# A change to a kernel

A Trainium2 kernel in Tile. Each change is traced through the code before it is run; then its result is given, and at the end why.

## The inputs

From the reference program:

~~~python
D_MODEL = 1024
BATCH = 1
SEQ = 512
DEPTH = 1
CHUNK = 64
Q_BLOCK = 128
EPS = 1e-6
D_MIX = D_MODEL
M_HEADS = 4
M_WIDTH = D_MIX // 2
M_HEAD_DIM = M_WIDTH // M_HEADS
CONV_WIDTH = 4
A_HEADS = 4
A_WIDTH = D_MIX - M_WIDTH
A_HEAD_DIM = A_WIDTH // A_HEADS
A_QK_DIM = A_HEAD_DIM // 2
IN_SIZES = (2 * M_WIDTH, M_WIDTH, M_WIDTH, M_HEADS, M_HEADS, A_WIDTH, A_WIDTH, A_WIDTH)
IN_COLS = sum(IN_SIZES)
IN_SPLITS = tuple(int(s) for s in np.cumsum(IN_SIZES)[:-1])
N_GROUPS = 4
EXPERTS_PER_GROUP = 8
N_EXPERTS = N_GROUPS * EXPERTS_PER_GROUP
TOP_K = 2
D_EXPERT = D_MODEL // 2
MOE_BLOCK = 256
PLE_DIM = 256
MIX_WIDTH = D_MODEL
POOL_WIDTH = MIX_WIDTH // 2
POOL_WINDOWS = (2, 4, 8, 16)
N_POOL_GROUPS = len(POOL_WINDOWS)
POOL_GROUP = POOL_WIDTH // N_POOL_GROUPS
HEAD_DIM = 64
ATTN_WIDTH = MIX_WIDTH - POOL_WIDTH
N_Q_HEADS = ATTN_WIDTH // HEAD_DIM
N_KV_HEADS = 2
GQA_GROUP = N_Q_HEADS // N_KV_HEADS
KV_WIDTH = N_KV_HEADS * HEAD_DIM
WINDOW = 128
BLOCK = 128
def setup_inputs(seed=0):
    out = dict(first_inputs(seed))
    for name, value in second_inputs(seed + 1).items():
        if name != "x":
            out[name + "_2"] = value
    return out
def setup_inputs(seed=0):
    import zlib
    import numpy as np
    out = dict(_drawn_inputs(seed))
    spreads = {}
    factors = {'norm1_w': 2.843,
     'b_igate': 64.0,
     'conv_b': 4.494,
     'm_norm_w': 3.349,
     'q_norm_w': 5.755,
     'k_norm_w': 4.75,
     'lambda_q1': 5.272,
     'a_norm_w': 3.881,
     'norm2_w': 3.847,
     'b_group': 6.177,
     'b_expert': 4.472,
     'attn_sinks_2': 200.0,
     'ln1_b_2': 2.889,
     'ln2_b_2': 3.154,
     'b_ple_gate_2': 8.0}
    for name, (base, spread) in spreads.items():
        noise = np.random.default_rng([zlib.crc32(name.encode()), seed]).standard_normal(out[name].shape)
        drawn = base * np.exp(spread * noise) if base else spread * noise
        out[name] = __import__('jax').numpy.asarray(drawn.astype(out[name].dtype))
    for name, factor in factors.items():
        out[name] = (out[name] * factor).astype(out[name].dtype)
    return out
~~~

## The kernel

This version passes the check below. Parts that the changes do not touch are left out, as marked.

~~~python
# ... lines 1 to 5 stand in the diff
from concourse._compat import with_exitstack
F32 = mybir.dt.float32
F32R = mybir.dt.float32r
BF16 = mybir.dt.bfloat16
I32 = mybir.dt.int32
U32 = mybir.dt.uint32
AF = mybir.ActivationFunctionType
ALU = mybir.AluOpType
AX = mybir.AxisListType
PSUM = bass.MemoryType.PSUM
S, D = 512, 1024
NT = 4
# ... lines 18 to 23 left out
def hybrid_moe_block(ctx: ExitStack, tc: tile.TileContext, A, out):
    nc = tc.nc
    V, P, T, G = nc.vector, nc.scalar, nc.tensor, nc.gpsimd
    def bcast(ap, n, offset=0):
        return bass.AP(tensor=ap.tensor, offset=ap.offset + offset, ap=[[0, 128], [1, n]])
    const = ctx.enter_context(tc.tile_pool(name="const", bufs=1))
    small = ctx.enter_context(tc.tile_pool(name="small", bufs=4))
    big = ctx.enter_context(tc.tile_pool(name="big", bufs=3))
    psp = ctx.enter_context(tc.tile_pool(name="psp", bufs=2, space=PSUM))
    slots = ctx.enter_context(tc.tile_pool(name="slots", bufs=1, side="right"))
    NSLOT = 11
    RO = (10, 0, 1, 13, 14, 11, 12, 2, 4, 3, 5, 6, 7, 8, 9)
    def slot(i, dt=F32):
        if i >= 13:
            return mp.tile([128, 2048], dt, name=f"slot{i}", tag="zz" if i == 13 else "yy", bufs=1)
        if i >= NSLOT:
            return prt.tile([128, 2048], dt, name=f"slot{i}", tag=f"s{i}", bufs=1)
        return slots.tile([128, 2048 if 6 <= i < 10 else WB], dt, name=f"slot{i}", tag=f"s{i}")
    cur = {"raw": (0, 1), "hi": (2, 3), "lo": (4, 5), "n": 0}
    NPS = {"mm": 3, "sc": 2, "pt": 2, "po": 1}
    def bank(tag, shape=(128, 512)):
        return psp.tile(list(shape), F32, name=f"ps_{tag}", tag=tag, bufs=NPS[tag])
    def big_tile(shape, dt, name):
        return big.tile(shape, dt, name=name, tag="b16", bufs=3)
    def wload(parts, nk, n):
# ... lines 49 to 51 left out
        for src, c, *ks in parts:
            if ks:
                nc.sync.dma_start(rv[:, ks[0]:ks[1]], src)
            else:
                nc.sync.dma_start(rv[:, :, o:o + c], src)
                o += c
        return rv
    def wsplit(rv, nk, n, by_head=False, dst=None, eng=None):
# ... lines 60 to 63 left out
        for h in range(2):
# ... lines 65 to 69 left out
            P.activation(h_, r_, AF.Copy)
            (eng or V).tensor_tensor(l_, r_, h_.bitcast(F32), op=ALU.subtract)
        return hv, lv
    def wblock(parts, nk=8, n=256, **kw):
        return wsplit(wload(parts, nk, n), nk, n, **kw)
    def mm3(ps, lh, ll, rh, rl, first=True, last=True):
        seq = list(zip(lh, rh)) + list(zip(lh, rl)) + list(zip(ll, rh))
        for i, (a, b) in enumerate(seq):
            T.matmul(ps, a, b, start=first and i == 0, stop=last and i == len(seq) - 1)
    def rsqrt(dst, xh, n):
        t = small.tile([128, n], I32, name=f"rsi{n}")
        V.tensor_scalar(t, xh.bitcast(I32), 1, None, op0=ALU.logical_shift_right)
# ... lines 82 to 84 left out
        for it in range(3):
# ... lines 86 to 90 left out
            V.scalar_tensor_tensor(dst if it == 2 else y, a, 1.5, y, op0=ALU.subtract, op1=ALU.mult, reverse0=True)
    def run_all(*gens):
        gens = [iter(g) for g in gens]
        while gens:
            gens = [g for g in gens if next(g, StopIteration) is not StopIteration]
    x_in = A["x"].rearrange("o (t p) d -> p (o t) d", p=128)
    w_in = A["w_in"].rearrange("o (k p) n -> p (o k) n", p=128)
    es1 = ExitStack()
    pA = es1.enter_context(tc.tile_pool(name="pA", bufs=1))
    esx = ExitStack()
    px = esx.enter_context(tc.tile_pool(name="px", bufs=2))
    xts = []
    n1 = px.tile([1, D], F32, name="n1", bufs=1)
    nc.scalar.dma_start(n1, A["norm1_w"])
    def wi(c0, n):
        return [(w_in[:, :, c0:c0 + n], n)]
    C_MV, C_MO, C_G, C_AQ, C_AK, C_AV = 1024, 1536, 2048, 2056, 2568, 3080
    for t in range(NT):
        xt = px.tile([128, D], F32, name="xt", bufs=4)
# ... lines 110 to 116 left out
    ones = const.tile([128, 128], F32)
    V.memset(ones, 1.0)
    warm = bank("po")
    for _ in range(N_WARM):
        T.matmul(warm[:, :128], ones, ones, start=True, stop=True)
    n1row = [bank("sc"), bank("sc")]
    for j in range(2):
        T.matmul(n1row[j], ones[0:1], n1[:, 512 * j:512 * j + 512], start=True, stop=True)
    jp = pA.tile([128, 128], I32)
    G.iota(jp, pattern=[[1, 128]], base=0, channel_multiplier=-1)
    ident = const.tile([128, 128], F32)
    V.tensor_scalar(ident, jp, 0.0, None, op0=ALU.is_equal)
# ... lines 129 to 136 left out
    def turn(src, t, dh, dl, nch=8, c0=0):
        for j in range(0, nch, 4):
            pt = bank("pt", (128, 4, 128))
            for c in range(4):
                T.transpose(pt[:, c], src[:, (j + c) * 128:(j + c + 1) * 128], ident)
            ts = slice(t * 128, (t + 1) * 128)
            P.activation(dh[:, c0 + j:c0 + j + 4, ts], pt, AF.Copy)
            V.tensor_tensor(dl[:, c0 + j:c0 + j + 4, ts], pt, dh.bitcast(F32)[:, c0 + j:c0 + j + 4, ts], op=ALU.subtract)
    for t in range(NT):
        xn = px.tile([128, D], F32, name="xn", bufs=4)
        ss = small.tile([128, 1], F32, name="ss")
        P.activation(xn, xts[t], AF.Square, accum_out=ss)
        rs = small.tile([128, 1], F32, name="rs")
        rsqrt(rs, half_ms(ss, D, EPS), 1)
# ... lines 151 to 157 left out
    wk = es1.enter_context(tc.tile_pool(name="wk", bufs=2, reuse_waits="tile"))
    tri_incl = pA.tile([128, 128], F32)
    V.tensor_scalar(tri_incl, jp, 0.0, None, op0=ALU.is_ge)
    tri_strict = const.tile([128, 128], F32)
    V.tensor_scalar(tri_strict, jp, 0.0, None, op0=ALU.is_gt)
# ... lines 163 to 188 left out
    for i, nm in enumerate(("lambda_q1", "lambda_k1", "lambda_q2", "lambda_k2")):
# ... lines 190 to 193 left out
    def tok_proj(w, t, ncol, c0=0):
        hi, lo = w
        ps = bank("mm")
        ts = slice(t * 128, (t + 1) * 128)
        mm3(ps[:, :ncol], [hTh[:, k, ts] for k in range(8)], [hTl[:, k, ts] for k in range(8)],
            [hi[:, k, c0:c0 + ncol] for k in range(8)], [lo[:, k, c0:c0 + ncol] for k in range(8)])
        return ps
    def feat_proj(w, c0):
        hi, lo = w
        ps = bank("mm")
        mm3(ps, [hi[:, k, c0:c0 + 128] for k in range(8)], [lo[:, k, c0:c0 + 128] for k in range(8)],
# ... lines 205 to 222 left out
    def qk_units(c0, b, is_k, blk=None):
        blk = blk or wblock(wi(c0 + 256 * b, 256))
        qn = []
        for t in range(NT):
# ... lines 227 to 230 left out
            P.activation(q, ps[:, :256].rearrange("p (g d) -> p g d", g=4), AF.Copy)
# ... lines 232 to 240 left out
        for h in range(2):
            hd = 2 * b + h
            pt = bank("pt", (128, 4, 128))
# ... lines 244 to 253 left out
    def copy_units(c0, b, dst):
        blk = wblock(wi(c0 + 256 * b, 256), eng=G)
        for t in range(NT):
            ps = tok_proj(blk, t, 256)
            dst(t, b, ps[:, :256])
            yield
    def av_dst(t, b, ps):
        P.activation(av[:, t, 256 * b:256 * b + 256], ps, AF.Copy)
    def mv_dst(t, b, ps):
        P.activation(mv1[:, t, 2 * b:2 * b + 2, :128], ps.rearrange("p (h d) -> p h d", h=2), AF.Copy)
    def mo_units(b):
        n = 256 if b == 0 else 264
        blk = wblock(wi(C_MO + 256 * b, n), n=n)
        for t in range(NT):
            ps = tok_proj(blk, t, n)
            th = wk.tile([128, 256], F32, name="sq")
            P.activation(th, ps[:, :256], AF.Tanh, scale=0.5)
# ... lines 271 to 273 left out
            yield
    def diff_units(h):
        po = bank("po", (128, NT, 128))
        r0s = small.tile([128, NT], F32, name="r0s")
        for t in range(NT):
# ... lines 279 to 283 left out
            scs = [bank("sc"), bank("sc")]
            for c in range(2):
                cs = slice(64 * c, 64 * c + 64)
                T.matmul(scs[c][:, :L], aqT[h][cs, ts], akT[h][cs, :L], start=True, stop=True)
            for c in range(2):
                sc = scs[c]
                V.memset(sc[0:64, L - 64:L], -BIG)
                V.tensor_reduce(nm[:, c:c + 1], sc[:, :L], axis=AX.X, op=ALU.max, negate=True)
                pc = wk.tile([128, S], F32, name=f"p{c}")
                P.activation(pc[:, :L], sc[:, :L], AF.Exp, bias=nm[:, c:c + 1], accum_out=sm[:, c:c + 1])
                p.append(pc)
            yield
# ... lines 296 to 301 left out
            pt = bank("pt", (128, 4, 128))
            for j in range(t + 1):
                T.transpose(pt[:, j], p[0][:, j * 128:(j + 1) * 128], ident)
            aT = wk.tile([128, 4, 128], F32, name="aT")
            P.activation(aT[:, :t + 1], pt[:, :t + 1], AF.Copy)
            for j in range(t + 1):
                T.matmul(po[:, t], aT[:, j], av[:, j, h * 128:(h + 1) * 128], start=j == 0, stop=j == t)
        norm_turn(po, r0s, anc, EPS, 4 + h)
        yield
    def norm_turn(o, f, wcol, eps, chunk):
        ss = small.tile([128, NT], F32, name="qss")
        for t in range(NT):
            sq = wk.tile([128, 128], F32, name="nsq", bufs=1)
            P.activation(sq, o[:, t], AF.Square, scale=f[:, t:t + 1] if f is not None else 1.0, accum_out=ss[:, t:t + 1])
# ... lines 316 to 321 left out
        pt = bank("pt", (128, 4, 128))
        on = wk.tile([128, NT, 128], F32, name="on", bufs=1)
        for t in range(NT):
            P.activation(on[:, t], o[:, t], AF.Copy, scale=rs[:, t:t + 1])
            T.transpose(pt[:, t], on[:, t], ident)
        ptf = pt.rearrange("p a b -> p (a b)")
        hmTh[chunk] = hm_slab(chunk, 0)
        hmTl[chunk] = hm_slab(chunk, 1)
        P.activation(hmTh[chunk], ptf, AF.Copy, scale=wcol)
        V.scalar_tensor_tensor(hmTl[chunk], ptf, wcol, hmTh[chunk].bitcast(F32), op0=ALU.mult, op1=ALU.subtract)
# ... lines 332 to 334 left out
    def gates():
# ... lines 336 to 339 left out
        P.activation(gt[:, 1], gt[:, 0], AF.Exp, scale=-1.0)
        P.activation(gt[:, 2], gt[:, 1], AF.Ln, bias=1.0)
        V.tensor_scalar(gt[:, 3], gf, 0.0, None, op0=ALU.min)
        V.tensor_tensor(gt[:, 3], gt[:, 3], gt[:, 2], op=ALU.subtract)
        pF = bank("sc", (128, NT, 4))
        T.matmul(pF, tri_incl, gt[:, 3], start=True, stop=False, skip_group_check=True)
        for j in range(NT - 1):
            T.matmul(pF[:, j + 1:], ones, gt[:, 3, j:j + 1].to_broadcast([128, NT - 1 - j, 4]),
                     start=False, stop=j == NT - 2, skip_group_check=True)
        V.tensor_tensor(gcol, gi, pF, op=ALU.subtract)
        V.tensor_copy(gt[:, 4], pF)
        pg = bank("sc", (4, 512))
        for t in range(NT):
            T.transpose(pg[:, t * 128:(t + 1) * 128], gcol[:, t], ident)
# ... lines 354 to 356 left out
        V.tensor_tensor_scan(Mrow, grow, grow, 0.0, op0=ALU.max, op1=ALU.max)
# ... lines 358 to 360 left out
        pM = bank("sc", (128, NT, 4))
        for t in range(NT):
            T.transpose(pM[:, t], Mrow[:, t * 128:(t + 1) * 128], ident[:4, :4])
        V.tensor_tensor(gt[:, 5], gt[:, 4], pM, op=ALU.add)
        P.activation(em, gt[:, 5], AF.Exp, scale=-1.0)
    mqk = {}
    def mlstm_proj_units(h):
        blk = wblock([(w_in[:, :, h * 128:(h + 1) * 128], 128), (w_in[:, :, 512 + h * 128:512 + (h + 1) * 128], 128)])
        for i in range(2):
# ... lines 370 to 372 left out
            P.activation(y, ps, AF.Identity, bias=col("conv_b", ch), scale=col("conv_w", 3 * 8 + ch))
# ... lines 374 to 378 left out
            P.activation(th, y, AF.Tanh, scale=0.5)
            V.scalar_tensor_tensor(y, th, 1.0, y, op0=ALU.add, op1=ALU.mult)
            mqk[h, i] = y
            yield
    def mlstm_units(h):
# ... lines 384 to 390 left out
        for j in range(NT):
            n = S - 128 * j
            d = wk.tile([128, n], F32, name=f"D{j}", bufs=1)
# ... lines 394 to 396 left out
            ps = bank("sc")
            T.matmul(ps[:, :n], k[:, 128 * j:128 * (j + 1)], q[:, 128 * j:], start=True, stop=True)
            V.scalar_tensor_tensor(d, ps[:, :n], 0.25 * 128.0 ** -0.5, d, op0=ALU.mult, op1=ALU.mult)
            PT.append(d)
            yield
        o = wk.tile([128, NT, 128], F32, name="oh")
        for t in range(NT):
            pn = bank("pt", (128, 129))
            for j in range(t + 1):
                T.matmul(pn, PT[j][:, (t - j) * 128:(t - j + 1) * 128], mv1[:, j, h], start=j == 0, stop=j == t)
# ... lines 407 to 413 left out
            if t % 2:
                yield
        norm_turn(o, None, col("m_norm_w"), 4 * EPS, h)
        yield
    aq0 = qk_units(C_AQ, 0, False, blk0)
    next(aq0)
    pc0 = bank("pt")
    T.transpose(pc0[:, :r], vrow[:r], ident[:r, :r])
# ... lines 422 to 424 left out
    for _ in range(3):
        next(aq0)
    ak0 = qk_units(C_AK, 0, True, wsplit(raw1, 8, 256, eng=G))
    next(ak0), next(ak0), next(ak0)
    for _ in aq0:
        pass
    next(ak0)
    av0 = copy_units(C_AV, 0, av_dst)
    next(av0), next(av0), next(av0)
# ... lines 434 to 445 left out
    V.scalar_tensor_tensor(neglam, lx[:, 1:2], LAMBDA_INIT, lx[:, 0:1], op0=ALU.subtract, op1=ALU.subtract)
# ... lines 447 to 460 left out
    x1 = big_tile([128, NT, D], F32, "x1")
    def wo_tile(w, ws, ks, t, c0, n):
        ps = bank("mm")
        ts = slice(t * 128, (t + 1) * 128)
        mm3(ps[:, :n], [hmTh[k][:, ts] for k in ks], [hmTl[k][:, ts] for k in ks],
            [w[0][:, i, ws:ws + n] for i in range(len(ks))], [w[1][:, i, ws:ws + n] for i in range(len(ks))])
        xs = x1[:, t, c0:c0 + n]
        V.tensor_tensor(xs, ps[:, :n], xs, op=ALU.add)
    def woA_units():
        for b in range(4):
            w = wblock([(w_out[:, 4:8, 256 * b:256 * b + 256], 256, 0, 4), (w_out[:, 0:2, 256 * b:256 * b + 256], 256, 4, 6)],
                       nk=6, n=256)
            for t in range(NT):
                wo_tile(w, 0, (4, 5, 6, 7, 0, 1), t, 256 * b, 256)
                yield
    run_all(mlstm_units(2), mlstm_proj_units(3))
    G.dma_start(x1, x_in)
    run_all(mlstm_units(3), woA_units())
    woB = wblock([(w_out[:, 2:4], D)], nk=2, n=D)
    es1.close()
    wg_d = A["w_gate"].rearrange("o e (p k) n -> (o e) p k n", p=128)
# ... lines 482 to 488 stand in the diff
    for s in [s for g in GROUPS for s in g]:
        set_start[s] = len(chunk_src)
        for m in range(3):
            for kh in range(2):
# ... lines 493 to 509 stand in the diff
    ring_used = [0]
# ... lines 511 to 524 stand in the diff
    es3 = ExitStack()
    mp = es3.enter_context(tc.tile_pool(name="mp", bufs=2, reuse_waits="tile"))
    h2l = big_tile([128, NT, D], F32R, "h2l")
    h2h = big_tile([128, NT, D], F32R, "h2h")
    def x_tile():
        return mp.tile([128, 2048], F32, name="xT", tag="xT", bufs=1)
    wr = prt.tile([128, 8, 36], F32, name="wr")
    G.dma_start(wr[:, :, 0:4], A["w_group"].rearrange("o (k p) n -> p (o k) n", p=128))
    G.dma_start(wr[:, :, 4:36], A["w_expert"].rearrange("o (k p) n -> p (o k) n", p=128))
    n2p = prt.tile([128, 8], F32, name="n2p")
    G.dma_start(n2p, A["norm2_w"].rearrange("o (p k) -> p (o k)", p=128))
    rb = prt.tile([128, 36], F32, name="rb")
    G.dma_start(rb[:, 0:4], bcast(A["b_group"], 4))
    G.dma_start(rb[:, 4:36], bcast(A["b_expert"], 32))
    pin = prt.tile([128, NT, 256], F32, name="pin")
    G.dma_start(pin, A["p_2"].rearrange("a b (t p) c -> p (a b t) c", p=128))
    praw = prt.tile([128, 2, D], F32, name="praw")
    G.dma_start(praw, A["w_ple_2"].rearrange("o (k p) n -> p (o k) n", p=128))
    for k in range(8):
        V.tensor_scalar(wr[:, k], wr[:, k], col("norm2_w", k), None, op0=ALU.mult)
    xi = x_tile().bitcast(I32)
    ioti = xi[:, :256]
# ... lines 547 to 552 stand in the diff
    G.tensor_copy(iog, iogi)
    lg = prt.tile([128, NT, 40], F32, name="lg")
    G.memset(lg, -3.0e38)
    g8 = prt.tile([128, NT, 8], F32, name="g8")
    e8 = prt.tile([128, NT, 8], F32, name="e8")
    ef = prt.tile([128, NT, 2], F32, name="ef")
    oh = prt.tile([128, NT, 2, 32], F32, name="oh_e")
    tot = prt.tile([128, NT, 32], F32, name="tot")
    rk = prt.tile([128, NT, 2], F32, name="rk")
    slotn = prt.tile([128, NT, 2], F32, name="slotn")
    wt = prt.tile([128, NT, 2], F32, name="wt")
    def one_hot(oh_, sl, t, n):
        o = oh_[:, t, :n]
        V.tensor_scalar(o, io256[:, :n], sl[:, t, 0:1], None, op0=ALU.is_equal)
        V.scalar_tensor_tensor(o, io256[:, :n], sl[:, t, 1:2], o.bitcast(F32), op0=ALU.is_equal, op1=ALU.add)
    def group_hot():
        return prt.tile([128, NT, 256], F32R, name="ohp", bufs=1)
    rss, pls = {}, {}
    def route_a(t):
# ... lines 572 to 576 left out
        for j in range(2):
            pt = bank("pt", (128, 4, 128))
            for c in range(4):
                T.transpose(pt[:, c], xr[:, (4 * j + c) * 128:(4 * j + c + 1) * 128], ident)
            P.activation(hT[:, 4 * j:4 * j + 4], pt, AF.Copy)
# ... lines 582 to 584 left out
        rsqrt(rs, half_ms(ss, D, EPS), 1)
        pl = bank("sc", (128, 36))
        for k in range(8):
            T.matmul(pl, hT[:, k], wr[:, k], start=k == 0, stop=k == 7)
        rss[t], pls[t] = rs, pl
    def route_b(t):
# ... lines 591 to 605 left out
        V.tensor_tensor(oh[:, t], io256[:, None, :32].to_broadcast([128, 2, 32]),
                        ef[:, t, :, None].to_broadcast([128, 2, 32]), op=ALU.is_equal)
        V.tensor_tensor(tot[:, t], oh[:, t, 0], oh[:, t, 1], op=ALU.add)
        pc = bank("sc", (128, 32))
        for j in range(t + 1):
            T.matmul(pc, tri_strict if j == t else ones, tot[:, j], start=j == 0, stop=j == t)
        oj = small.tile([128, 2, 32], F32, name="oj", bufs=1)
        V.tensor_tensor(oj, oh[:, t], pc[:, None, :].to_broadcast([128, 2, 32]), op=ALU.mult)
# ... lines 614 to 618 left out
        V.tensor_tensor(slotn[:, t], near, far, op=ALU.add)
        one_hot(hot0, slotn, t, 256)
    def route_c(t):
        xr, rs = x1[:, t].rearrange("q (p k) -> q k p", k=8), rss[t]
        P.activation(h2h[:, t].rearrange("q (k p) -> q k p", k=8), xr, AF.Copy, scale=rs)
        P.activation(h2.rearrange("q (k p) -> q k p", k=8), xr, AF.Copy, scale=rs)
        G.tensor_tensor(h2l[:, t], h2, h2h.bitcast(F32)[:, t], op=ALU.subtract)
    hot0 = group_hot()
    xb = x_tile()
    hT, h2 = xb[:, :1024].rearrange("p (k s) -> p k s", k=8), xb[:, 1024:]
# ... lines 629 to 635 left out
    def evict_x(xT, j, ps, nb, n):
        if (j // nb) % 2:
            V.tensor_tensor(xT[:, j:j + nb, :n], ps, n2p[:, j:j + nb, None].to_broadcast([128, nb, n]), op=ALU.mult)
        else:
            for c in range(nb):
                P.activation(xT[:, j + c, :n], ps[:, c], AF.Copy, scale=n2p[:, j + c:j + c + 1])
    def dispatch(xt, oh_, n, by_tile=False):
        xT = xt[:, :8 * n].rearrange("p (k n) -> p k n", k=8)
        nb = 512 // n
        def part(ps, j, c, t):
            ds_ = slice((j + c) * 128, (j + c) * 128 + 128)
            for i, hh in enumerate((h2h, h2l)):
                T.matmul(ps[:, c], hh[:, t, ds_], oh_[:, t, :n],
                         start=i == 0 and t == 0 and (c == 0 or not by_tile), stop=i == 1 and t == NT - 1,
                         skip_group_check=by_tile)
        if by_tile:
            pss = [bank(b, (128, nb, n)) for b in ("mm", "mm", "mm", "po")]
            for t in range(NT):
                for j in range(4):
                    for c in range(nb):
                        part(pss[j], nb * j, c, t)
            for j in range(4):
                evict_x(xT, nb * j, pss[j], nb, n)
            return xT
        for j in range(0, 8, nb):
            ps = bank("pt", (128, nb, n))
            for c in range(nb):
                for t in range(NT):
                    part(ps, j, c, t)
            evict_x(xT, j, ps, nb, n)
        return xT
    def turn_hot(oh_, c0, n):
# ... lines 668 to 676 stand in the diff
        lent.extend(free.pop(0) for _ in range(4))
        wv = slot(lent[0], F32R)[:, :4 * S].rearrange("p (i k n) -> p i k n", i=2, k=2)
        pT = slot(lent[1], F32R)[:, :4 * S].rearrange("p (i k s) -> p i k s", i=2, k=2)
        for k in range(2):
            pt = bank("pt", (128, 4, 128))
            for t in range(NT):
                T.transpose(pt[:, t], pin[:, t, k * 128:(k + 1) * 128], ident)
            ptf = pt.rearrange("p a b -> p (a b)")
            P.activation(pT[:, 0, k], ptf, AF.Copy)
            V.tensor_tensor(pT[:, 1, k], ptf, pT.bitcast(F32)[:, 0, k], op=ALU.subtract)
        for h in range(2):
            hs = slice(512 * h, 512 * h + 512)
            P.activation(wv[:, 0], praw[:, :, hs], AF.Copy)
            V.tensor_tensor(wv[:, 1], praw[:, :, hs], wv.bitcast(F32)[:, 0], op=ALU.subtract)
            i = lent[2 + h]
            pres.append((i, slot(i)[:, :4 * S].rearrange("p (t n) -> p t n", t=NT)))
            yield
            for t in range(NT):
                ts = slice(t * 128, (t + 1) * 128)
                ps = bank("mm")
# ... lines 697 to 709 stand in the diff
            ps = bank("mm")
            for kh in range(2):
                for k in range(4):
                    for e in range(ne):
                        T.matmul(ps[w * e:w * e + w], xT[:, 4 * kh + k, c0 + w * e:c0 + w * e + w],
                                 wsrc(m, kh, e, k),
# ... lines 716 to 753 stand in the diff
    gw = prt.tile([128, NT, 8], F32, name="gw")
    for t in range(NT):
        V.tensor_scalar(gw[:, t, 0:1], g8[:, t, 0:1], -1.0, None, op0=ALU.mult)
        P.activation(gw[:, t, 4:8], lg[:, t, 0:4], AF.Exp, bias=gw[:, t, 0:1], accum_out=gw[:, t, 1:2])
    V.tensor_tensor(gw[:, :, 2:3], e8[:, :, 1:2], e8[:, :, 0:1], op=ALU.subtract)
    P.activation(gw[:, :, 2:3], gw[:, :, 2:3], AF.Exp)
    V.scalar_tensor_tensor(gw[:, :, 3:4], gw[:, :, 2:3], 1.0, gw[:, :, 1:2], op0=ALU.add, op1=ALU.mult)
    V.reciprocal(wt[:, :, 0:1], gw[:, :, 3:4])
    V.tensor_tensor(wt[:, :, 1:2], wt[:, :, 0:1], gw[:, :, 2:3], op=ALU.mult)
    cnt, key, pos, capt, of = [zz[:, 1024 + 32 * i:1056 + 32 * i] for i in range(5)]
    oi = zz.bitcast(I32)[0:1, 1184:1216]
    V.tensor_copy(cnt, pcn)
    io32 = io256[:, :32]
    V.scalar_tensor_tensor(key, cnt, 32.0, io32, op0=ALU.mult, op1=ALU.subtract)
    V.tensor_scalar(key[:, :N_FIXED], io256[:, :N_FIXED], -1.0, float(2 ** 20), op0=ALU.mult, op1=ALU.add)
    cmp_ = zz.bitcast(BF16)[:, :1024].rearrange("p (a b) -> p a b", a=32)
    sq32 = [128, 32, 32]
    V.tensor_tensor(cmp_, key[:, None, :].to_broadcast(sq32), key[:, :, None].to_broadcast(sq32), op=ALU.is_gt)
    V.tensor_reduce(pos, cmp_, axis=AX.X, op=ALU.add)
    c1 = cmp_[0:1]
    V.tensor_tensor(c1, pos[0:1, None, :].to_broadcast([1, 32, 32]), io32[0:1, :, None].to_broadcast([1, 32, 32]),
                    op=ALU.is_equal)
# ... lines 776 to 778 left out
    order.append(oi)
    V.tensor_scalar(capt, pos, 2.0 * N_PAIR, 32.0, op0=ALU.is_lt, op1=ALU.mult)
    V.tensor_scalar(capt, capt, 32.0, None, op0=ALU.add)
    ohp = zz[:, 768:1024].rearrange("p (t c e) -> p t c e", t=NT, c=2)
    ptk, near2, far2 = [zz[:, 1216 + 8 * i:1224 + 8 * i].rearrange("p (t c) -> p t c", t=NT) for i in range(3)]
    V.tensor_tensor(ohp, oh, pos[:, None, None, :].to_broadcast([128, NT, 2, 32]), op=ALU.mult)
    V.tensor_reduce(ptk, ohp, axis=AX.X, op=ALU.add)
    V.tensor_tensor(ohp, io32[:, None, None, :].to_broadcast([128, NT, 2, 32]),
                    ptk[:, :, :, None].to_broadcast([128, NT, 2, 32]), op=ALU.is_equal)
    V.tensor_scalar(near2, ptk, 32.0, 32.0 * 2 * N_PAIR, op0=ALU.mult, op1=ALU.add)
    V.scalar_tensor_tensor(near2, ptk, 64.0, near2, op0=ALU.mult, op1=ALU.min)
    V.tensor_tensor(near2, near2, rk, op=ALU.add)
    V.tensor_scalar(far2, ptk, 2.0 * N_PAIR, 32.0, op0=ALU.is_lt, op1=ALU.mult)
# ... lines 792 to 797 stand in the diff
    wds = prt.tile([128, NT, 32, 2], F32R, name="wds")
    V.tensor_copy(wds[:, :, :, 0], wd[:, :, 0])
    V.tensor_tensor(wds[:, :, :, 1], wd[:, :, 0], wds.bitcast(F32)[:, :, :, 0], op=ALU.subtract)
    def slot_weights(oh_, c0, ps):
        ne, w = len(ps), 128 // len(ps)
        pw = bank("po", (128, 2 * ne))
# ... lines 804 to 810 stand in the diff
    def overflow():
        NB = 24
        novi = prt.tile([128, 32], I32, name="novi")
        nov = prt.tile([128, 32], F32, name="nov")
        V.tensor_tensor(nov, cnt, capt, op=ALU.subtract)
        V.tensor_scalar(novi, nov, 0.0, 63.0, op0=ALU.max, op1=ALU.add)
        V.tensor_scalar(novi, novi, 6, None, op0=ALU.logical_shift_right)
        V.tensor_copy(nov, novi)
        oincl = prt.tile([128, 32], F32, name="oincl")
        V.tensor_tensor_scan(oincl, nov, nov, 0.0, op0=ALU.add, op1=ALU.bypass)
        obase = prt.tile([128, 32], F32, name="obase")
        V.tensor_tensor(obase, oincl, nov, op=ALU.subtract)
        novt = prt.tile([1, 1], I32, name="novt")
        V.tensor_copy(novt, oincl[0:1, 31:32])
        n_over = nc.values_load(novt[0:1, 0:1], min_val=0, max_val=NB - 1)
        with tc.If(n_over > 0):
            osl = prt.tile([128, NT, 2], F32, name="osl")
            V.tensor_scalar(obase, obase, 64.0, None, op0=ALU.mult)
            V.tensor_tensor(obase, obase, capt, op=ALU.subtract)
            for t in range(NT):
# ... lines 831 to 837 left out
                V.tensor_tensor(osl[:, t], b0, q0, op=ALU.subtract)
            ce = zz[0:1, :NB * 32].rearrange("p (b e) -> p b e", b=NB)
            V.tensor_tensor(ce, io256[0:1, :NB, None].to_broadcast([1, NB, 32]),
                            oincl[0:1, None, :].to_broadcast([1, NB, 32]), op=ALU.is_ge)
            oe = prt.tile([1, NB], F32, name="oe")
            V.tensor_reduce(oe, ce, axis=AX.X, op=ALU.add)
            oei = prt.tile([1, NB], I32, name="oei")
# ... lines 845 to 847 left out
                nc.sync.dma_start(oetab.rearrange("b o -> o b"), oei)
            with tc.For_i(0, n_over, 1) as i:
                ei = prt.tile([1, 1], I32, name="lei")
                nc.sync.dma_start(ei, oetab[bass.ds(i, 1)])
                ev = nc.sync.value_load(ei[0:1, 0:1], min_val=0, max_val=31)
                oh_ = group_hot()
                pw = bank("po", (128, 2))
                for t in range(NT):
                    one_hot(oh_, osl, t, 64)
                    for c in range(2):
                        o = small.tile([128, 64], F32, name="o1", tag="oj", bufs=1)
# ... lines 859 to 904 stand in the diff
    FR = [i for i in free + held if i < NSLOT] + lent
    cur.update(raw=(FR[0], FR[1]), hi=(FR[2], FR[3]), lo=(FR[4], FR[5]), n=0)
    w_in2 = A["w_in_2"].rearrange("o (k p) n -> p (o k) n", p=128)
    def wi2(*spans):
        return wblock([(w_in2[:, :, a:b], b - a) for a, b in spans])
    kv = wi2((1024, 1280))
    h_h = big_tile([128, 8, S], F32R, "h_h")
    h_l = big_tile([128, 8, S], F32R, "h_l")
    def tok3(w, t, ncol, c0=0):
        hi, lo = w
        ps = bank("mm")
        ts = slice(t * 128, (t + 1) * 128)
        mm3(ps[:, :ncol], [h_h[:, k, ts] for k in range(8)], [h_l[:, k, ts] for k in range(8)],
            [hi[:, k, c0:c0 + ncol] for k in range(8)], [lo[:, k, c0:c0 + ncol] for k in range(8)])
        return ps
    def feat3(w, c0, ps=None, a=0, b=S):
        hi, lo = w
        ps = ps or bank("mm")
        mm3(ps[:, a:b], [hi[:, k, c0:c0 + 128] for k in range(8)], [lo[:, k, c0:c0 + 128] for k in range(8)],
# ... lines 924 to 929 left out
    es6 = ExitStack()
    pa = es6.enter_context(tc.tile_pool(name="pa", bufs=2, reuse_waits="tile"))
# ... lines 932 to 935 left out
    for i in range(3):
        G.memset(pads[i][:, :16], 0.0)
    G.memset(kT[0][64:], 0.0)
    G.memset(kT[1][:64], 0.0)
    def swa_units(c, qT):
        sc = pa.tile([128, NT, 2, 256], F32, name="sc")
        mx = small.tile([128, NT, 2], F32, name="wmx")
        for n in range(NT):
            j0 = 0 if n else 128
            ps = bank("sc", (128, 2, 256))
            for g in range(2):
                T.matmul(ps[:, g, j0:], qT[:, n * 128:(n + 1) * 128], kT[g][:, (n - 1) * 128 + j0:(n + 1) * 128],
                         start=True, stop=True)
            V.scalar_tensor_tensor(sc[:, n, :, j0:], ps[:, :, j0:], 0.125, bias[:, c, :, j0:],
                                   op0=ALU.mult, op1=ALU.add)
            V.tensor_reduce(mx[:, n], sc[:, n, :, j0:], axis=AX.X, op=ALU.max)
            yield
        sk = sink[:, None, :, c].to_broadcast([128, NT, 2])
        V.tensor_tensor(mx, mx, sk, op=ALU.max)
# ... lines 955 to 957 left out
        V.tensor_tensor(es_, nm, sk, op=ALU.add)
# ... lines 959 to 962 left out
        def soft(n):
            j0 = 0 if n else 128
            for g in range(2):
                P.activation(sc[:, n, g, j0:], sc[:, n, g, j0:], AF.Exp, bias=nm[:, n, g:g + 1],
# ... lines 967 to 969 left out
            scn = sc[:, n, :, j0:]
            G.tensor_tensor(scn, scn, rr[:, n, :, None].to_broadcast([128, 2, 256 - j0]), op=ALU.mult)
        def mix(n):
            nj = 2 if n else 1
            pt = bank("pt", (128, 2, 2, 128))
            eT = pa.tile([128, 2, 2, 128], F32, name="eT")
            for g in range(2):
                for j in range(2 - nj, 2):
                    T.transpose(pt[:, g, j], sc[:, n, g, j * 128:(j + 1) * 128], ident)
            if n % 2:
                V.tensor_copy(eT[:, :, 2 - nj:], pt[:, :, 2 - nj:])
            else:
                P.activation(eT[:, :, 2 - nj:], pt[:, :, 2 - nj:], AF.Copy)
            for j in range(2 - nj, 2):
                for g in range(2):
                    gs = slice(64 * g, 64 * g + 64)
                    T.matmul(po[gs, n], vv[:, n - 1 + j, gs], eT[:, g, j], start=j == 2 - nj, stop=j == 1,
                             skip_group_check=True)
        soft(0)
        yield
        for n in range(NT):
# ... lines 991 to 993 left out
            yield
        pof = po.rearrange("p a b -> p (a b)")
        P.activation(yTh[1][:, c], pof, AF.Copy)
        V.tensor_tensor(yTl[1][:, c], pof, yTh[1].bitcast(F32)[:, c], op=ALU.subtract)
        yield
    def pool_group(g, ps):
        w = 2 ** (g + 1)
        P.activation(pads[0][:, 16:], ps, AF.Copy)
        src, dst = 0, 1
        for st in range(g + 1):
            d = 2 ** st
            V.tensor_tensor(pads[dst][:, 16:], pads[src][:, 16:], pads[src][:, 16 - d:16 + S - d], op=ALU.add)
            src, dst = dst, (2 if dst == 1 else 1)
        sT = pads[src][:, 16:]
        V.tensor_tensor(sT[:, :16], sT[:, :16], cfix[:, g], op=ALU.mult)
        dT = pa.tile([128, S], F32, name="dT", bufs=1)
        V.scalar_tensor_tensor(dT, sT, 1.0 / w, pads[0][:, 16:], op0=ALU.mult, op1=ALU.subtract)
        yield
        po = bank("mm")
        T.matmul(po, wp[:, g], dT, start=True, stop=True)
        P.activation(yTh[0][:, g], po, AF.Copy, scale=col("pool_scale_2", g))
        V.scalar_tensor_tensor(yTl[0][:, g], po, col("pool_scale_2", g), yTh[0].bitcast(F32)[:, g],
                               op0=ALU.mult, op1=ALU.subtract)
    qTs = {}
    def q_units(b):
        q0 = 512 + 128 * b
        w = wsplit(wload([(w_in2[:, :, q0 + 256 * g:q0 + 256 * g + 128], 128) for g in range(2)], 8, 256), 8, 256, True)
        for c in range(2):
            ps = feat3(w, 128 * c)
            qT = pa.tile([128, S], F32, name="qT")
            P.activation(qT, ps, AF.Copy)
            qTs[2 * b + c] = qT
            yield
    def u_units(b):
        w = wi2((256 * b, 256 * b + 256))
        for c in range(2):
            ps = feat3(w, 128 * c)
            yield from pool_group(2 * b + c, ps)
            yield
    for t in range(NT + 1):
        if t < NT:
            turn(x1[:, t], t, h_h, h_l)
        if t:
            ps = tok3(kv, t - 1, 256)
            V.tensor_copy(vv[:, t - 1], ps[:, 128:256])
            P.activation(kk[:, t - 1], ps[:, :128], AF.Copy)
    pt = bank("pt", (128, 4, 128))
    for t in range(NT):
        T.transpose(pt[:, t], kk[:, t], ident)
    ptf = pt.rearrange("p a b -> p (a b)")
    P.activation(kT[0][:64], ptf[:64], AF.Copy)
    P.activation(kT[1][64:], ptf[64:], AF.Copy)
    for _ in fill[0]:
        pass
    for h, (i, v) in enumerate(pres):
        nc.scalar.dma_start(ple[h].rearrange("(t p) n -> p t n", p=128), v)
    scr = pa.tile([128, NT, 2, 256], F32, name="sc")
    ndi = scr.bitcast(I32)[:, 0, 0]
    G.iota(ndi, pattern=[[1, 256]], base=-128, channel_multiplier=-1)
# ... lines 1053 to 1056 left out
    V.tensor_tensor(ob, ob, ob2, op=ALU.add)
# ... lines 1058 to 1066 left out
    G.iota(cnt, pattern=[[1, 16]], base=1, channel_multiplier=0)
# ... lines 1068 to 1075 left out
    def wo2_block(r0, nh):
        return wblock([(w_out2[:, r0:r0 + 4, 512 * nh:512 * nh + 512], 512)], nk=4, n=512)
    def wo2_tile(w, ks, t, nh):
        ps = bank("mm")
# ... lines 1080 to 1082 left out
        xs = x1[:, t, 512 * nh:512 * nh + 512]
        if ks[0] == 0:
            V.scalar_tensor_tensor(xs, xs, ALPHA, ps, op0=ALU.mult, op1=ALU.add)
        else:
            V.scalar_tensor_tensor(xs, ps, 1.0, xs, op0=ALU.mult, op1=ALU.add, accum_out=acc[:, t, nh:nh + 1])
    def wo2A_units():
        for nh in range(2):
            w = wo2_block(0, nh)
            for t in range(NT):
                wo2_tile(w, (0, 1, 2, 3), t, nh)
                yield
# ... lines 1094 to 1098 left out
    es7 = ExitStack()
    pv = es7.enter_context(tc.tile_pool(name="pv", bufs=2, reuse_waits="tile"))
    def row(nm):
        t = pv.tile([128, D], F32, name="row")
        nc.scalar.dma_start(t, bcast(A[nm], D))
        return t
    acc = const.tile([128, NT, 4], F32, name="acc")
    def layer_norm(t, gr, br, n):
        aj = small.tile([128, 4], F32, name="aj")
        nmu = small.tile([128, 1], F32, name="nmu")
        V.tensor_scalar(aj[:, :n], acc[:, t, :n], -1.0 / D, 0.0, op0=ALU.mult, op1=ALU.add, accum_out=nmu)
        ss = small.tile([128, 1], F32, name="ss")
        sq = pv.tile([128, D], F32, name="lnsq", bufs=1)
# ... lines 1112 to 1114 left out
        rsqrt(rs, half_ms(ss, D, 1e-5), 1)
# ... lines 1116 to 1119 left out
    for nh in range(2):
        raw = slot(cur["raw"][cur["n"] % 2])[:, :2048].rearrange("p (k n) -> p k n", k=4)
        for g in range(2):
            nc.sync.dma_start(raw[64 * g:64 * g + 64], w_out2h[2 + g, :, :, 512 * nh:512 * nh + 512])
        wB.append(wsplit(raw, 4, 512))
    for t in range(NT):
        for nh in range(2):
            wo2_tile(wB[nh], (4, 5, 6, 7), t, nh)
# ... lines 1128 to 1138 left out
    for hf in range(2):
# ... lines 1140 to 1148 left out
        for b in range(8):
            c0 = 2048 * hf + 256 * b
# ... lines 1151 to 1166 left out
        for nb in range(4):
            cs = slice(256 * nb, 256 * nb + 256)
            last = hf == 1 and nb == 3
            pss = [bank("mm"), bank("mm"), bank("sc"), bank("sc")]
            ws = {}
# ... lines 1172 to 1208 left out
    order = [(0, 0), (0, 1), (0, 2), (1, 0), (0, 3), (1, 1), (1, 2), (1, 3)]
# ... lines 1210 to 1216 left out
        ps = tok3(wg[b], t, 256)
        z = pv.tile([128, 256], F32, name="z", bufs=4)
        V.tensor_tensor(z, ps[:, :256], bg[:, cs], op=ALU.add)
        P.activation(z, z, AF.Tanh, scale=0.5)
# ... lines 1221 to 1244 left out
~~~

## The check

Each version is built for the chip and then run in the instruction-level simulator with its race detector on. The run must end, and the outputs must be finite and agree with the reference within bounds. A version can fail by a data race, a semaphore race, a deadlock, NaN or inf, wrong values, a read of memory that it has not written, or a refusal by the build. The simulator fills memory that was never written with NaN and refuses most reads of bytes that still belong to an earlier tile. Tile gives a tile its slot at its first write; tiles of one tag take their slots in the order in which the code first writes them, while other ready work may be reordered; a deadlock over slots is found when the kernel is built.

## Change 1, to the kernel above

~~~diff
--- before.py
+++ after.py
@@ -1,5 +1,5 @@
 import math
-from contextlib import ExitStack
+from contextlib import ExitStack, nullcontext
 import concourse.bass as bass
 import concourse.tile as tile
 from concourse import mybir
@@ -482,7 +482,7 @@
     wu_d = A["w_up"].rearrange("o e (p k) n -> (o e) p k n", p=128)
     wd_d = A["w_down"].rearrange("o e (p k) n -> (o e) p k n", p=128)
     N_FIXED, N_PAIR = 4, 8
-    GROUPS = ((0, 1), (8, 9), (2, 3), (4, 5), (6, 7), (10, 11))
+    GROUPS = ((0, 1), (8, 9), (2, 3), (4, 5), (10, 11), (6, 7))
     def positions(s):
         return range(2 * s, 2 * s + 2) if s < N_PAIR else range(4 * s - 16, 4 * s - 12)
     chunk_src, set_start = [], {}
@@ -493,17 +493,19 @@
                 for p in positions(s):
                     chunk_src.append((m, kh, p))
     chunks = []
-    S_PLE = GROUPS[-1][0]
-    cap = [set_start[S_PLE] + len(RO) - 2 - 4]
+    S_PLE = GROUPS[4][0]
+    cap = [set_start[S_PLE] + NSLOT - 4]
     order = []
     expert_of = {}
+    last_load = []
     def chunk_ap(m, kh, p):
         ks = slice(4 * kh, 4 * kh + 4) if m < 2 else slice(2 * kh, 2 * kh + 2)
         src = (wg_d, wu_d, wd_d)[m]
         if p < N_FIXED:
             return src[p, :, ks, :]
         if p not in expert_of:
-            expert_of[p] = nc.sync.value_load(order[0][0:1, p:p + 1], min_val=0, max_val=31)
+            with tc.issue_after(last_load[0]) if last_load else nullcontext():
+                expert_of[p] = nc.sync.value_load(order[0][0:1, p:p + 1], min_val=0, max_val=31)
         return src[bass.ds(expert_of[p], 1)].rearrange("e p k n -> p (e k) n")[:, ks, :]
     free = list(RO)
     held = []
@@ -511,14 +513,15 @@
     def load_chunks(at):
         while ring_used[0] < at:
             i = held.pop(0)
-            if i < 13:
+            if i < NSLOT:
                 free.append(i)
             ring_used[0] += 1
         while free and len(chunks) < min(cap[0], len(chunk_src)):
             held.append(free.pop(0))
             m, kh, p = chunk_src[len(chunks)]
             c = slot(held[-1])[:, :2048].rearrange("p (k n) -> p k n", k=2 if m == 2 else 4)
-            nc.sync.dma_start(c, chunk_ap(m, kh, p))
+            src = chunk_ap(m, kh, p)
+            last_load[:] = [nc.sync.dma_start(c, src).ins]
             chunks.append(c)
     es_rt = ExitStack()
     prt = es_rt.enter_context(tc.tile_pool(name="prt", bufs=1, reuse_waits="tile"))
@@ -547,6 +550,10 @@
     G.iota(ioti, pattern=[[1, 256]], base=0, channel_multiplier=0)
     io256 = prt.tile([128, 256], F32, name="io256")
     G.tensor_copy(io256, ioti)
+    psi = xi[:, 288:300]
+    G.iota(psi, pattern=[[128, 12]], base=0, channel_multiplier=1)
+    pslot = prt.tile([128, 12], F32, name="pslot")
+    G.tensor_copy(pslot, psi)
     iogi = xi[:, 256:288]
     G.iota(iogi.rearrange("p (a b) -> p a b", a=4), pattern=[[1, 4], [0, 8]], base=0, channel_multiplier=0)
     iog = prt.tile([128, 32], F32, name="iog")
@@ -668,9 +675,7 @@
         pt = bank("pt", (128, NT, 128))
         for t in range(NT):
             T.transpose(pt[:n, t], oh_.bitcast(F32)[:, t, c0:c0 + n], ident)
-        oT = yy[:, 3].rearrange("p (t n) -> p t n", t=NT)
-        P.activation(oT[:n], pt[:n], AF.Copy)
-        return oT
+        P.activation(oTs[0][:n].rearrange("p (t n) -> p t n", t=NT), pt[:n], AF.Copy)
     pres, lent = [], []
     def ple_units():
         cap[0] = len(chunk_src)
@@ -697,13 +702,16 @@
                 mm3(ps, [pT[:, 0, k, ts] for k in range(2)], [pT[:, 1, k, ts] for k in range(2)],
                     [wv[:, 0, k] for k in range(2)], [wv[:, 1, k] for k in range(2)])
                 P.activation(pres[h][1][:, t], ps, AF.Copy, scale=0.5)
-                yield
+                if t % 2:
+                    yield
+        free.extend(lent[:2])
+        del lent[:2]
     fill = [iter(()), 0]
     def fill_in():
         if fill[1]:
             fill[1] -= 1
-            next(fill[0])
-    def expert_rows(xT, c0, n, hot, wsrc, w=64):
+            next(fill[0], None)
+    def expert_rows(xT, c0, n, w, weight, y, wsrc, between=lambda: None):
         ne = n // w
         gu = []
         for m in range(2):
@@ -716,38 +724,49 @@
                                  start=kh == 0 and k == 0, stop=kh == 1 and k == 3, skip_group_check=True)
             gu.append(ps)
             fill_in()
-        oT, ws = hot()
         sl = zz[:, :512]
         P.activation(sl[:n], gu[0][:n], AF.Silu)
         V.tensor_tensor(sl[:n], sl[:n], gu[1][:n], op=ALU.mult)
+        between()
         pt = bank("pt", (128, 4, 128))
         for c in range(4):
             T.transpose(pt[:, c, :n], sl[:n].rearrange("s (p c) -> s c p", c=4)[:, c], ident[:n, :n])
         hT = zz[:, 512:1024].rearrange("p (c n) -> p c n", c=4)
         P.activation(hT[:, :, :n], pt[:, :, :n], AF.Copy)
+        ws = weight()
+        pss = [bank("mm"), bank("mm")]
+        for kh in range(2):
+            for nh in range(2):
+                for k in (2 * kh, 2 * kh + 1):
+                    for e in range(ne):
+                        T.matmul(pss[nh][w * e:w * e + w], hT[:, k, w * e:w * e + w], wsrc(2, nh, e, k),
+                                 start=k == 0, stop=k == 3, skip_group_check=True)
         for nh in range(2):
-            ps = bank("mm")
-            for k in range(4):
-                for e in range(ne):
-                    T.matmul(ps[w * e:w * e + w], hT[:, k, w * e:w * e + w], wsrc(2, nh, e, k),
-                             start=k == 0, stop=k == 3, skip_group_check=True)
-            yh, yl = yy[:, alt("y")], yy[:, 2]
-            P.activation(yh[:n], ps[:n], AF.Copy, scale=ws[:n])
-            V.scalar_tensor_tensor(yl[:n], ps[:n], ws[:n], yh.bitcast(F32)[:n], op0=ALU.mult, op1=ALU.subtract)
+            ps = pss[nh]
+            yh, yl = [y[:n, i, 512 * nh:512 * nh + 512] for i in range(2)]
+            P.activation(yh, ps[:n], AF.Copy, scale=ws[:n])
+            V.scalar_tensor_tensor(yl, ps[:n], ws[:n], yh.bitcast(F32), op0=ALU.mult, op1=ALU.subtract)
+            fill_in()
+    def combine(parts, n=128):
+        for nh in range(2):
             for t in range(NT):
                 pc = bank("sc")
-                T.matmul(pc, oT[:n, t], yh[:n], start=True, stop=False)
-                T.matmul(pc, oT[:n, t], yl[:n], start=False, stop=True)
+                for i, (oT, y) in enumerate(parts):
+                    for l in range(2):
+                        T.matmul(pc, oT[:n, 128 * t:128 * t + 128], y[:n, l, 512 * nh:512 * nh + 512],
+                                 start=i == 0 and l == 0, stop=i == len(parts) - 1 and l == 1)
                 xs = x1[:, t, 512 * nh:512 * nh + 512]
                 V.tensor_tensor(xs, pc, xs, op=ALU.add)
-            fill_in()
     xT = dispatch(x_tile(), hot0, 256, by_tile=True)
     pcn = bank("po", (128, 32))
     for t in range(NT):
         T.matmul(pcn, ones, tot[:, t], start=t == 0, stop=t == NT - 1)
     zz = mp.tile([128, 2048], F32, name="zz", tag="zz", bufs=1)
-    yy = mp.tile([128, 4, 512], F32R, name="yy", tag="yy", bufs=1)
-    turns = {"y": 0, "lw": 0}
+    ys = [mp.tile([128, 2, D], F32R, name="ya", tag="yy", bufs=1), prt.tile([128, 2, D], F32R, name="yb", tag="s11", bufs=1)]
+    so = prt.tile([128, 4, 512], F32R, name="so", tag="s12", bufs=1)
+    srow = [so.bitcast(F32)[:, c] for c in range(2)]
+    oTs = [so[:, 2 + i] for i in range(2)]
+    turns = {"lw": 0}
     def alt(nm):
         turns[nm] ^= 1
         return turns[nm]
@@ -792,6 +811,17 @@
     V.tensor_tensor(far2, rk, far2, op=ALU.subtract)
     V.tensor_scalar(far2, far2, 32.0, -65536.0, op0=ALU.is_ge, op1=ALU.mult)
     V.tensor_tensor(slotn, near2, far2, op=ALU.add)
+    def slot_rows():
+        for c in range(2):
+            ps = bank("sc")
+            for t in range(NT):
+                dg = zz[:, 1280 + 128 * t:1408 + 128 * t]
+                V.tensor_scalar(dg, ident, slotn[:, t, c:c + 1], None, op0=ALU.mult)
+                T.matmul(ps[:, 128 * t:128 * t + 128], ones, dg, start=True, stop=True, skip_group_check=True)
+            P.activation(srow[c], ps, AF.Copy)
+    def hot_rows(st, oT):
+        V.tensor_scalar(oT, srow[0], pslot[:, st:st + 1], None, op0=ALU.is_equal)
+        V.scalar_tensor_tensor(oT, srow[1], pslot[:, st:st + 1], oT.bitcast(F32), op0=ALU.is_equal, op1=ALU.add)
     wd = zz[:, 512:768].rearrange("p (t c e) -> p t c e", t=NT, c=2)
     V.tensor_tensor(wd, ohp, wt[:, :, :, None].to_broadcast([128, NT, 2, 32]), op=ALU.mult)
     V.tensor_tensor(wd[:, :, 0], wd[:, :, 0], wd[:, :, 1], op=ALU.add)
@@ -804,7 +834,7 @@
         for t in range(NT):
             T.matmul(pw, oh_[:, t, c0:c0 + 128], wds[:, t, ps[0]:ps[0] + ne].rearrange("p e i -> p (e i)"),
                      start=t == 0, stop=t == NT - 1)
-        ws = mp.tile([128, 1], F32, name="ws", bufs=3)
+        ws = mp.tile([128, 1], F32, name="ws", bufs=5)
         for e in range(ne):
             V.tensor_reduce(ws[w * e:w * e + w], pw[w * e:w * e + w, 2 * e:2 * e + 2], axis=AX.X, op=ALU.add)
         return ws
@@ -859,46 +889,68 @@
                         V.tensor_scalar(o, io256[:, :64], osl[:, t, c:c + 1], None, op0=ALU.is_equal)
                         T.matmul(pw[:64, 0:1], o, wt[:, t, c:c + 1], start=t == 0 and c == 0,
                                  stop=t == NT - 1 and c == 1)
-                ws = mp.tile([128, 1], F32, name="ws", bufs=3)
+                ws = mp.tile([128, 1], F32, name="ws", bufs=5)
                 V.tensor_copy(ws[:64], pw[:64, 0:1])
                 xb = x_tile()
                 xT = dispatch(xb, oh_, 64)
-                oT = turn_hot(oh_, 0, 64)
+                turn_hot(oh_, 0, 64)
                 def wsrc(m, half, e, k):
                     i = alt("lw")
                     w = xb[:, 512 + 512 * i:1024 + 512 * i]
                     src = (wg_d, wu_d, wd_d)[m][bass.ds(ev, 1)].rearrange("e p k n -> p (e k) n")
                     nc.sync.dma_start(w, src[:, 4 * half + k] if m < 2 else src[:, k, 512 * half:512 * half + 512])
                     return w
-                expert_rows(xT, 0, 64, lambda: (oT, ws), wsrc)
+                expert_rows(xT, 0, 64, 64, lambda: ws, ys[0], wsrc)
+                combine([(oTs[0], ys[0])], 64)
                 V.tensor_scalar(osl, osl, -64.0, None, op0=ALU.add)
+    def hots(g):
+        oh_ = group_hot()
+        sl = small.tile([128, NT, 2], F32, name="slp")
+        V.tensor_scalar(sl, slotn, -128.0 * GROUPS[g][0], None, op0=ALU.add)
+        for t in range(NT):
+            one_hot(oh_, sl, t, 256)
+        return oh_
+    def weigh(g, oh_):
+        return [slot_weights(oh_, 128 * i, positions(st)) for i, st in enumerate(GROUPS[g])]
+    ready = [xT, None]
+    pending = []
+    def flush():
+        if pending:
+            combine(pending)
+            pending.clear()
     for g, sets in enumerate(GROUPS):
-        if g:
-            oh_ = group_hot()
-            sl = small.tile([128, NT, 2], F32, name="slp")
-            V.tensor_scalar(sl, slotn, -128.0 * sets[0], None, op0=ALU.add)
-            for t in range(NT):
-                one_hot(oh_, sl, t, 256)
-            xT = dispatch(x_tile(), oh_, 256)
-        else:
-            oh_ = hot0
+        xT, wss = ready
         for i, st in enumerate(sets):
             ps = positions(st)
             if st == S_PLE:
                 load_chunks(set_start[st])
-                fill[:] = [ple_units(), 6]
+                fill[:] = [ple_units(), 8]
                 fill_in()
             def wsrc(m, half, e, k):
                 c = set_start[st] + len(ps) * (2 * m + (half if m < 2 else k // 2))
-                if e == 0 and k == 0 and (m < 2 or half == 0):
+                if e == 0 and (k == 0 if m < 2 else half == 0 and k % 2 == 0):
                     load_chunks(c)
                 return chunks[c + e][:, k] if m < 2 else chunks[c + e][:, k % 2, 512 * half:512 * half + 512]
-            def hot():
-                return turn_hot(oh_, 128 * i, 128), slot_weights(oh_, 128 * i, ps)
-            expert_rows(xT, 128 * i, 128, hot, wsrc, 128 // len(ps))
+            def between():
+                if i == 0:
+                    flush()
+                    if g == 0:
+                        slot_rows()
+                        wss.extend(weigh(0, hot0))
+                elif g + 1 < len(GROUPS):
+                    oh_ = hots(g + 1)
+                    ready[:] = [dispatch(x_tile(), oh_, 256), weigh(g + 1, oh_)]
+            if g == 0 and i == 0:
+                wss = []
+            expert_rows(xT, 128 * i, 128, 128 // len(ps), lambda i=i: wss[i], ys[i], wsrc, between)
+            hot_rows(st, oTs[i])
+        pending[:] = [(oTs[i], ys[i]) for i in range(2)]
         if g == 1:
+            flush()
             load_chunks(set_start[GROUPS[2][0]])
             overflow()
+            last_load.clear()
+    flush()
     es3.close()
     es_rt.close()
     ple = tc.dram_tile([2, S, 512], F32, name="ple")
~~~

### Trace

1. The diff in order.
   - Import: `nullcontext` is added.
   - `GROUPS`: (10, 11) now comes before (6, 7). `S_PLE = GROUPS[4][0]` = 10. `cap` becomes `set_start[10] + NSLOT - 4`.
   - `last_load`/`issue_after`: expert-index loads are queued behind the last chunk DMA on sync.
   - `load_chunks`: only slots below 11 return to the ring.
   - `pslot`: new [128, 12] tile, staged in `xi[:, 288:300]`.
   - `turn_hot`: writes `oTs[0]`.
   - `ple_units`: fewer yields, and it hands back two lent slots.
   - `expert_rows`: two down-projection banks, `y` passed in, a `between` hook. `combine` is split off.
   - `ya` takes tag `yy`, `yb` tag `s11`, `so` tag `s12`.
   - `slot_rows`/`hot_rows`: use `zz[:, 1280:1792]` and two `sc` banks.
   - `ws` goes to 5 buffers.
   - Main loop: the next group's `dispatch` moves into the previous group's second set, and combines are deferred.

2. Chunk numbering. Sets below 8 have 2 positions and 12 chunks; the others have 4 positions and 24 chunks. Starts in the new order are set 0: 0, 1: 12, 8: 24, 9: 48, 2: 72, 3: 84, 4: 96, 5: 108, 10: 120, 11: 144, 6: 168, 7: 180, with the end at 192. `chunk_src` and the loop both follow `GROUPS`, so they agree.

3. Are the ring's slots reused under `yb` and `so`? RO gives chunk 3 slot 13, chunk 4 slot 14, chunk 5 slot 11 and chunk 6 slot 12. `if i < NSLOT: free.append(i)` drops all four after first use. Chunks 3 to 6 are gate and up weights of set 0 (0-3 gate, 4-7 up). `so` is first written in `slot_rows` and `ya` by the first `P.activation(yh, ...)`, both emitted after those matmuls. `yb` is first written in set 1. All are 2048 words under the same tags. The reuse has no later reader to wait for.

4. Does the PLE loan fit? cap = 120 + 11 - 4 = 127. At set 10, `load_chunks(120)` leaves chunks 120..126 held, 7 slots, so 4 are free for `lent.extend(free.pop(0) for _ in range(4))`. Set 10 needs 4 chunks at a time: the down loop loads at `half == 0 and k % 2 == 0`, that is c = 136 for k = 0 and c = 140 for k = 2. Chunks 136..139 have served both `nh` values before 140 is requested, since `kh` is the outer loop. Seven slots suffice.

5. Does the generator finish? It yields 3 times per half, 6 in all; the 7th `next` returns the two slots, and an 8th meets the `None` default. One call comes at set 10, four in its `expert_rows`, and the rest in set 11. `wv` and `pT` have been read by then.

6. Down projection: `pss` are two separate `mm` banks. For `ne` = 2 or 4 the outputs start at 64e or 32e; `start=k == 0` clears whole quadrants, and the Trainium skill's PSUM page says groups in different quadrants of one bank are independent. With three `mm` buffers the interleaved PLE tiles still have one to rotate through.

7. Hot rows. `iota` with pattern [[128, 12]] and multiplier 1 makes `pslot[p, st]` = 128·st + p, exact in fp32 up to 1535. `ones` times the diagonal `dg` puts each token's slot on every partition; the four column ranges of one bank each start and stop alone, and `first_mm` clears bits, not data. `dg` columns 1280..1791 miss `oi` (1184:1216) and `far2` (ending at 1240). `oT` therefore equals the former transpose, and `srow` is written at g = 0 before the first `hot_rows`.

8. Weights and closures. For g = 0, `wss = []` is set before `expert_rows`, and `between` extends it before `weight()`. Later groups get the list from `ready`. At most two current and two next `ws` tiles live, plus one in overflow, against 5.

9. Now the x tile. `x_tile` returns `mp.tile([128, 2048], F32, name="xT", tag="xT", bufs=1)`: one slot. For g = 0, i = 1, the gate and up matmuls read the old xT, then `between` runs `dispatch(x_tile(), oh_, 256)`. The new tile's first write in `evict_x` waits for readers that all stand earlier in the code, so this trip works.

10. Trip g = 1. At i = 1 (set 9) the condition `elif g + 1 < len(GROUPS)` is 2 < 6, so group 2's tile is dispatched into the only slot and kept in `ready`. Its readers are the gate and up matmuls of sets 2 and 3, in trip g = 2. Before the change, group 2's `dispatch` stood in trip g = 2, after `overflow()`.

11. After set 9, `if g == 1:` calls `flush()`, `load_chunks(72)` and `overflow()`. Inside `tc.If(n_over > 0)` and its `For_i`, `xb = x_tile()` asks for the same tag. First writes of one tag follow code order, so `xb` comes after group 2's tile and needs its release. That release waits on matmuls emitted after the whole conditional block.

12. Could those matmuls be moved ahead? The `If` is scheduled as a discrete unit that outside instructions cannot interleave with, and the readers follow it in the code. Nothing printed moves them before it; the code itself treats the block as a boundary, clearing `last_load` after it. Does a second buffer exist? No: `bufs=1` is explicit. Does it depend on `n_over` at run time? No: the allocation is traced either way.

13. The other tiles crossing `overflow`: `ohp` was last read by `dispatch` and `weigh`, both before the block; `ys[0]` and `oTs[0]` were consumed by `flush()`. Only the x tile is held across it.

14. Ranking. The ring counts, PLE loan, PSUM grouping, hot rows and closures hold. The x tile is a circular wait: the overflow block wants the slot of group 2's inputs, and their readers sit behind that block. It is fixed by the code's structure, independent of data, and should surface as a slot deadlock while the kernel is built. The expected result is a deadlock; the remaining chance rests on the scheduler hoisting set 2's and set 3's matmuls over the conditional.

Verdict before the run: it deadlocks (chance of passing: 7 in 100).

### Result

The version deadlocked.

~~~text
DeadlockException: Deadlock detected!
Tile xT_5201 (needed by I-5099, BassTileConditionalBlock from kernel.py::856) is waiting for a slot of tag 'xT' (without tag= or offset=, a tile's tag is its name) of pool 'mp' (bufs=1); all of that tag's slots are held by xT_4846.
If the tiles on a line above must be live at the same time, raise bufs= for their tag or give some of them another tag.
  line 1293, in kernel: with tile.TileContext(nc) as tc:
~~~

## Trying a fix

Steps 9 to 12 found it. `xT_4846`, the holder, is group 2's tile from `between` in trip g = 1; `xT_5201`, wanted by conditional block I-5099, is `xb` inside `overflow()`. The holder's readers follow that block, so group 2's dispatch belongs after `overflow()`.

~~~diff
--- before.py
+++ after.py
@@ -914,4 +914,7 @@
         return [slot_weights(oh_, 128 * i, positions(st)) for i, st in enumerate(GROUPS[g])]
     ready = [xT, None]
+    def prepare(g):
+        oh_ = hots(g)
+        ready[:] = [dispatch(x_tile(), oh_, 256), weigh(g, oh_)]
     pending = []
     def flush():
@@ -938,7 +941,6 @@
                         slot_rows()
                         wss.extend(weigh(0, hot0))
-                elif g + 1 < len(GROUPS):
-                    oh_ = hots(g + 1)
-                    ready[:] = [dispatch(x_tile(), oh_, 256), weigh(g + 1, oh_)]
+                elif g != 1 and g + 1 < len(GROUPS):
+                    prepare(g + 1)
             if g == 0 and i == 0:
                 wss = []
@@ -951,4 +953,5 @@
             overflow()
             last_load.clear()
+            prepare(g + 1)
     flush()
     es3.close()
~~~

Before `overflow()` the x tile in the slot is group 1's, whose last readers are set 9's gate and up matmuls, so `xb` can take it; group 2's tile follows and `ready` is filled before trip 2 unpacks it. No space is added, and `ws` tiles cross the block less. The other early dispatches cross no conditional. The remaining risk is a fault in the new ring order, the `so` and `yb` tags or `issue_after` that the deadlock hid. Chance of passing: 82 in 100.

The patched version was refused by the build.

~~~text
DOES NOT COMPILE: [INTERNAL_ERROR] [NCC_INLA001] Unhandled exception with message: === BIR verification failed ===
Reason: Instruction output is consumed by FP32r matmult I-4590 but is not rounded to FP32r
Instruction: I-4198
Opcode: Activation
Instruction Source: (Activation: I-4198)Source Kernel "kernel:"File "kernel.py",line 821
Output index: 0
Argument AP:
Access Pattern: [[2048,128],[1,512]]
Offset: 0
Memory Location: {so_4106}@SB<0,102528>(128x8192)#Internal DebugInfo: <so_4106||[128, 4, 512]>
[cut]
~~~

### A second try, on top of the first

The first try's cause held: the deadlock is gone, and a build refusal that it hid shows now. Activation I-4198 writes `[[2048,128],[1,512]]` at offset 0 of `so_4106`: that is `P.activation(srow[c], ps, AF.Copy)` for c = 0, through the change's `so.bitcast(F32)[:, c]`. FP32r matmul I-4590 consumes `so`, whose columns from 1024 are `oTs`, read in `combine`. The code reads `srow` only with the vector engine, so the build likely judges the tile as one location; the message is cut. The repair must give both `srow` writes F32R output. Slots used in matches are integers up to 1535, eleven significant bits; the hi and lo splits likely imply twelve per part. An own F32 tile would need 4 KiB more, with unknown room.

~~~diff
--- before.py
+++ after.py
@@ -765,5 +765,5 @@
     ys = [mp.tile([128, 2, D], F32R, name="ya", tag="yy", bufs=1), prt.tile([128, 2, D], F32R, name="yb", tag="s11", bufs=1)]
     so = prt.tile([128, 4, 512], F32R, name="so", tag="s12", bufs=1)
-    srow = [so.bitcast(F32)[:, c] for c in range(2)]
+    srow = [so[:, c] for c in range(2)]
     oTs = [so[:, 2 + i] for i in range(2)]
     turns = {"lw": 0}
@@ -821,6 +821,6 @@
             P.activation(srow[c], ps, AF.Copy)
     def hot_rows(st, oT):
-        V.tensor_scalar(oT, srow[0], pslot[:, st:st + 1], None, op0=ALU.is_equal)
-        V.scalar_tensor_tensor(oT, srow[1], pslot[:, st:st + 1], oT.bitcast(F32), op0=ALU.is_equal, op1=ALU.add)
+        V.tensor_scalar(oT, srow[0].bitcast(F32), pslot[:, st:st + 1], None, op0=ALU.is_equal)
+        V.scalar_tensor_tensor(oT, srow[1].bitcast(F32), pslot[:, st:st + 1], oT.bitcast(F32), op0=ALU.is_equal, op1=ALU.add)
     wd = zz[:, 512:768].rearrange("p (t c e) -> p t c e", t=NT, c=2)
     V.tensor_tensor(wd, ohp, wt[:, :, :, None].to_broadcast([128, NT, 2, 32]), op=ALU.mult)
~~~

Every printed compute write to `so` then has F32R output, as `oTs` already had, so the refusal should go; `ys` is written the same way. Slots stay exact if F32R keeps eleven significant bits, and those pushed down by 65536 may round but remain negative and match no `pslot`. Fewer bits would merge slots and give wrong values. No space is added. Behind the build, a race or wrong value in the reordered ring could still show. Chance of passing: 80 in 100.

The patched version passed the check.

The pass, in the simulator and not on a chip, bears out both causes; it does not prove twelve bits per part. The deferral cures the cycle and gives up group 2's early dispatch; the others stay. The second patch cures the refusal for the build, though no matmul reads `srow`: it meets the build's rule and mends no wrong matmul operand. "The repair must give both `srow` writes F32R output" is too strong: a separate F32 tile was another way, its room untested.

## Why change 1 failed

The first rule comes from the message and the code: a conditional block cannot wait for a slot that only readers held behind the block release. Before the change, group 2's `dispatch` stood after `overflow()`, which protected the same `x_tile()` calls.

The second rule comes from the build's refusal: an Activation's write to a tile that an FP32r matmul consumes must have FP32r output. The refused write and `oTs` share `so` but not columns, so the build judged the tile as a whole. Before the change no row of slots was stored there: `turn_hot` wrote the F32R view `oT` of `yy` directly.

On a chip. The build stops while the instructions are being ordered, so no program exists and nothing reaches a chip.

The trace in hindsight. The forecast of a deadlock was right. Steps 10 and 11 decided it. Step 13's "Only the x tile is held across it" is false: `weigh(g + 1, oh_)` has by then also made group 2's two `ws` tiles, read by `weight()` after the block; five buffers hold them with overflow's one. Step 3 is incomplete: it checks `so`, `ya` and `yb`, but slot 13 carries tag "zz", and `zz` is written by `V.tensor_copy(cnt, pcn)` before the code reaches set 0's matmuls. Set 0's gate and up matmuls do not read `zz` and no conditional block stands between, so they can be ordered before that write; the first load of chunk 3 may be in left-out lines, and the pass shows that the order works. Step 7 checks the values of `srow` but not that its F32 writes share a tile with FP32r operands, which the build refused once the deadlock was gone. Step 12 rested partly on unprinted scheduler behaviour; the result settles that those matmuls did not free the slot in time. The counts in steps 2, 4 and 5 hold on recount. In the patched version group 2's x tile and `ws` tiles are made after the block.

To carry over. When a prefetch moves a tile's allocation ahead of a conditional block in Tile, check whether the block's body takes the same tag and whether anything holds the prefetched tile's readers behind the block; with `bufs=1` the two then wait on each other. When one tile holds both FP32r matmul operands and other data, check the output dtype of every compute instruction that writes to it.
